# A change to a kernel

A Trainium2 kernel in raw Bass. Each change is traced through the code before it is run; then its result is given, and at the end why.

## The inputs

From the reference program:

~~~python
D_MODEL = 1024
BATCH = 1
SEQ = 512
DEPTH = 1
HEAD_DIM = 128
MIX_WIDTH = D_MODEL
GDN_WIDTH = MIX_WIDTH // 2
RET_WIDTH = MIX_WIDTH - GDN_WIDTH
GDN_HEADS = GDN_WIDTH // HEAD_DIM
RET_HEADS = RET_WIDTH // HEAD_DIM
SHORT_CONV = 4
FFN_CONV = 3
D_FF = ((8 * D_MODEL // 3 + 255) // 256) * 256
CHUNK = 64
RET_ROPE_BASE = 10000.0
EPS = 1e-6
IN_SPLITS = (GDN_WIDTH, GDN_WIDTH, GDN_WIDTH, GDN_WIDTH, GDN_HEADS, GDN_HEADS,
             RET_WIDTH, RET_WIDTH, RET_WIDTH, RET_WIDTH)
IN_COLS = 4 * GDN_WIDTH + 2 * GDN_HEADS + 4 * RET_WIDTH
DEPTH_2 = 2
N_MIXERS = 3
HEAD_DIM_2 = 64
BLOCK = 128
D_FF_2 = 4 * D_MODEL
A_HEADS = D_MODEL // HEAD_DIM_2
A_GROUPS = ((128, 1, 6), (512, 4, 5), (2048, 16, 5))
B_HEADS = D_MODEL // (2 * HEAD_DIM_2)
C_HEADS = D_MODEL // HEAD_DIM_2
C_KV_HEADS = 4
C_GROUP = C_HEADS // C_KV_HEADS
GRID_W = 64
ROPE_THETA = 10000.0
AXIS_ROPE_DIM = HEAD_DIM_2 // 2
NUM_BUCKETS = 32
REL_MAX_DISTANCE = 1024
REL_BIAS_HEADS = A_HEADS
def setup_inputs(seed=0):
    out = dict(first_inputs(seed))
    for name, value in second_inputs(seed + 1).items():
        if name != "x":
            out[name + "_2"] = value
    return out
def setup_inputs(seed=0):
    import zlib
    import numpy as np
    out = dict(_drawn_inputs(seed))
    spreads = {}
    factors = {'gdn_norm_w': 5.841,
     'mlp_norm_w': 3.957,
     'norm_mix_g_2': 4.802,
     'norm_final_g_2': 8.258,
     'b_lambda_2': 5.019,
     'b_subln_g_2': 45.772,
     'norm_mlp_g_2': 3.367}
    for name, (base, spread) in spreads.items():
        noise = np.random.default_rng([zlib.crc32(name.encode()), seed]).standard_normal(out[name].shape)
        drawn = base * np.exp(spread * noise) if base else spread * noise
        out[name] = __import__('jax').numpy.asarray(drawn.astype(out[name].dtype))
    for name, factor in factors.items():
        out[name] = (out[name] * factor).astype(out[name].dtype)
    return out
~~~

## The kernel

This version passes the check below. Parts that the changes do not touch are left out, as marked.

~~~python
import math
from contextlib import ExitStack
import numpy as np
import concourse.bass as bass
from concourse import mybir
F32 = mybir.dt.float32
F32R = mybir.dt.float32r
ALU = mybir.AluOpType
ACT = mybir.ActivationFunctionType
AX_X = mybir.AxisListType.X
P = 128
SEQ = 512
D = 1024
KD = D // P
TOK = SEQ // P
EPS = 1e-6
FAR = 1e30
GDN_HEADS = 4
RET_HEADS = 4
# ... lines 20 to 24 left out
HEADS = 16
HD = 64
BUCKETS = 32
DIFF_HEADS = 8
LAMBDA_INIT = 0.8 - 0.6 * math.exp(-0.3)
GROUPS = ((1, 6), (4, 5), (16, 5))
SIDE = 64
GC = 256
UNIT = KD * GC
def t5_bucket(rel):
    half = BUCKETS // 2
    exact = half // 2
    n = np.abs(rel)
    nf = np.maximum(n, 1).astype(np.float32)
# ... lines 39 to 56 stand in the diff
for _name, _n in CONST_PARTS:
    CONST_AT[_name] = (CONST_COLS, _n)
    CONST_COLS += _n
ALL_COLS = CONST_COLS
for _name, _n in LATE_PARTS:
    CONST_AT[_name] = (ALL_COLS, _n)
    ALL_COLS += _n
FIRST_CONSTS = 3 * P + 1
def shape_constants():
    c = np.zeros((P, ALL_COLS), np.float32)
    def put(name, a):
        at, n = CONST_AT[name]
        c[:, at:at + n] = np.asarray(a, np.float64).reshape(P, n)
    i, j = np.arange(P)[:, None], np.arange(P)[None, :]
    put("ident", i == j)
# ... lines 72 to 81 left out
    put("turn", turn)
    lev = np.zeros((P, LEVELS * P))
    row, pair = i % SIDE, np.arange(SIDE)[None, :]
    lev[:, 0:SIDE] = (row % 2 == 1) & (pair == row - 1)
    lev[:, SIDE:2 * SIDE] = row == pair
    for n in range(1, LEVELS - 1):
        q = np.arange(SIDE // 2)[None, :]
        lev[:, P + (n - 1) * SIDE // 2:P + n * SIDE // 2] = row >> n == 2 * (q >> n)
    put("levels", lev)
    angle = np.repeat(1.0 / (np.float32(10000.0) ** np.linspace(0.0, 1.0, P // 2, dtype=np.float32)), 2)
    phase = angle[:, None].astype(np.float32) * np.arange(SEQ, dtype=np.float32)[None, :]
    put("cos", np.cos(phase.astype(np.float64)))
    put("sin", np.sin(phase.astype(np.float64)))
    gap = np.arange(SEQ)[None, :] - np.arange(P)[:, None]
    dec = np.zeros((P, RET_HEADS, SEQ))
# ... lines 97 to 112 stand in the diff
    put("fold_mask", np.concatenate([i % 4 == k, i // 32 == k], 1))
    put("eps", np.full((P, 1), EPS))
    return c
NEAR_STARTS = ((0, 64), (-64, 64), (-64, 0))
# ... lines 117 to 122 left out
PAR_N = 0
# ... lines 124 to 128 left out
PART_OF = [next(i for i, (a, b) in enumerate(PARTS_IN) if a <= f < b) for f in range(KD)]
LAST_IN = len(PARTS_IN) - 1
def laid_out(inputs):
    x = inputs["x"][0].T.reshape(KD, P, SEQ)
    rows = [inputs[n].reshape(-1, P) for n in ("gdn_conv_w", "attn_norm_w", "mlp_norm_w", "final_norm_w", "norm_mix_g_2",
# ... lines 134 to 144 stand in the diff
    def __init__(self, weights, kt, upg, cols, step, iters):
        self.laid = len(weights.shape) == 4
# ... lines 147 to 149 left out
        self.u0, self.g0 = Projection.units, Projection.groups
        Projection.units += self.per * iters
        Projection.groups += len(cols) * iters
        self.norm = False
def build(nc, t, out):
# ... lines 155 to 158 left out
    def sb(name, shape, dt=F32):
        return ctx.enter_context(nc.sbuf_tensor(name, shape, dt))
# ... lines 161 to 163 left out
    with ctx:
        hT = sb("hT", [P, KD, SEQ])
        raw = sb("raw", [P, 2, UNIT])
        w_hi = sb("w_hi", [P, 2, UNIT], F32R)
        w_lo = sb("w_lo", [P, 2, UNIT], F32R)
        consts = sb("consts", [P, CONST_COLS])
        par = sb("par", [P, PAR_N])
        ffn_w = sb("ffn_w", [P, FFN_CONV_ROWS])
        scratch = sb("scratch", [P, KD, SEQ])
# ... lines 173 to 179 stand in the diff
            at, n = CONST_AT[name]
            v = consts[:, at:at + n]
            return v
        ident, upper, ones = const("ident"), const("upper"), const("ones")
        mean_head, mean_model = const("mean_head"), const("mean_model")
        eps = const("eps")
        def par_col(name, n=0):
            return par[:, PAR_AT[name] + n:PAR_AT[name] + n + 1]
        def tiles_of(v):
            return [v[:, k, :] for k in range(v.shape[1])]
        _, x_rows = region(("x_behind", [P, KD, SEQ], F32), ("x_rows", [P, TOK, D], F32))
# ... lines 191 to 194 left out
            ("g_A", [P, TOK, 4, P], F32), ("g_kd", [P, TOK, 4, P], F32), ("g_X", [P, TOK, 4, P], F32), ("g_rp", [P, TOK, SEQ], F32),
            ("proj", [P, 32, SEQ], F32), ("g_u", [P, 4, P], F32), ("g_S", [P, 4, P], F32), ("g_small", [P, 14, 16], F32))
# ... lines 197 to 204 stand in the diff
            ("a_pT", [P, 4, SEQ], F32))
        spent = CONST_AT["turn"][0]
        a_vn = consts[:, spent:spent + 15 * P].rearrange("p (c d) -> p c d", c=5)
        a_vc = consts[:, spent + 15 * P:spent + 27 * P].rearrange("p (c d) -> p c d", c=4)
# ... lines 209 to 219 stand in the diff
        MIX_ORDER = tuple(range(8))
        ATT_HI, ATT_LO = tiles_of(ff_hi)[8:16], tiles_of(ff_lo)[0:8]
        N_HI, N_LO, FF_HI, FF_LO = (tiles_of(v) for v in (n_hi, n_lo, ff_hi, ff_lo))
        a_cls = scratch[:, 0:2, :].rearrange("p a s -> p (a s)")[:, 0:5 * P].rearrange("p (h k) -> p h k", h=5)
        a_far = scratch[:, 1:3, :].rearrange("p a s -> p (a s)")[:, P:6 * P].rearrange("p (h k) -> p h k", h=5)
# ... lines 225 to 230 left out
        b_s = scratch[:, :, :].rearrange("p (a j) s -> p a j s", j=2)
        g_eR = scratch[:, 0:4, :].rearrange("p c (h d) -> p c h d", h=4)
        g_T, g_Y = (scratch[:, 2 * i:2 * i + 2, :].rearrange("p a (c h d) -> p (a c) h d", c=2, h=4) for i in range(2))
        HALVES = (slice(0, SIDE), slice(SIDE, P))
# ... lines 235 to 239 left out
        r_model, r_head = r_cols[:, 0:TOK], r_cols[:, TOK:TOK + 8 * TOK]
# ... lines 241 to 256 left out
        norm_sq, norm_six, norm_two, norm_r, norm_hi, norm_lo = (
            sem(n) for n in ("norm_sq", "norm_six", "norm_two", "norm_r", "norm_hi", "norm_lo"))
# ... lines 259 to 263 left out
        def at(name):
            if name not in stages:
                stages[name] = sem(name)
            return stages[name]
        w_in, w_out = t["w_units"], t["w_out"][0]
        w_up, w_down = t["w_up"][0], t["w_down"][0]
# ... lines 270 to 279 left out
        UNIT_KINDS = (((0, 0), (1, 0), (2, 0), (0, 1), (1, 1), (2, 1), (0, 2), (1, 2), (0, 3), (1, 3), (2, 2), (2, 3)),
                      ((0, 0), (1, 0), (2, 0), (0, 1), (1, 1), (2, 1), (0, 2), (1, 2), (0, 3), (1, 3), (2, 2), (2, 3)))
        p_qkvs, p_o, p_in, p_dn = [], [], [], []
# ... lines 283 to 292 left out
        for ph in residual_from.values():
            ph.norm = True
        p_qkv = p_qkvs[1]
# ... lines 296 to 301 left out
        A_KEYS = [((1, 4, 7, 9)[tile // 2], tile % 2 == 1) for tile, _ in A_PAIRS]
# ... lines 303 to 305 left out
        A_TURNED = {56: 0, 63: 1, 66: 2, 82: 3, 90: 4, 97: 5, 110: 6, 142: 7, 147: 8, 187: 9}
        A_VALUES = {58: 0, 67: 1, 82: 2, 88: 3, 106: 4, 122: 5, 123: 6, 185: 7, 187: 8}
        A_STAGED = {51: (0, 0), 52: (0, 1), 57: (0, 2), 97: (1, 0), 99: (1, 1), 103: (1, 2), 178: (2, 0), 179: (2, 1),
                    181: (2, 2), 186: (3, 0)}
        A_HIGH = {19: 1, 26: 2, 43: 3, 63: 4, 83: 5, 90: 6, 113: 7, 132: 8, 148: 9, 167: 10, 170: 11}
        A_LOW = {32: 2, 58: 3, 69: 4, 86: 5, 100: 6, 118: 7, 130: 8, 144: 9, 175: 10, 179: 11}
        A_IN_PLACE = {29: 0, 44: 1}
        A_GROUPS = {176: 0}
        A_SPREAD = {179: 0}
# ... lines 315 to 365 left out
        AFTER_KS = {1: [("rv", c) for c in range(TOK)], 2: [("ro", 0)], 3: [("ro", 1)]}
# ... lines 367 to 373 stand in the diff
            ring += [(name, c) for c in range(TOK)]
        ring += [("rot", n) for n in range(4)]
        ring += [("A0", c) for c in range(TOK)]
        for n in range(1, LEVELS):
            ring += [("P", n, c) for c in range(TOK)] + LEVEL_BESIDE.get(n, []) + [("Z", n, c) for c in range(TOK)]
            if n < LEVELS - 1:
                ring += [("T", n, c) for c in range(TOK)]
        for c in range(TOK):
            ring += ([("ks", c)] if c else []) + AFTER_KS.get(c, []) + [("u", c)] + [("rs", c, j) for j in range(TOK)]
            ring += ([("ds", c)] if c < TOK - 1 else []) + [("o", c)]
        ring += [("ro", 2), ("ro", 3), ("rms", 0)] + [("rms_b", n) for n in range(4)] + [("rms", 1)]
        ring += [("rms_b", n) for n in range(4, 8)]
        ring += norm_ring(1)
        ring += [("norm", 2), ("norm_b", 2), ("norm_b", 3)]
# ... lines 388 to 425 left out
        def ring_slot(key):
            i, before = ring_place[key]
            return bank[i], ring_free[i], before
        def ring_group(pe, key):
            b, free, before = ring_slot(key)
            if before:
                pe.wait_ge(free, before)
            return b
        def ring_filled(ins):
            ins.then_inc(ring_ready, 1)
        def ring_read(eng, key):
            b, free, before = ring_slot(key)
            eng.wait_ge(ring_ready, ring_at[key] + 1)
            return b
        def ring_done(eng, ins, key):
            b, free, before = ring_slot(key)
            ins.then_inc(free, 1)
            eng.wait_ge(free, before + 1)
# ... lines 444 to 457 left out
        def own_dve(dve, ins):
            own(dve, ins, d_own)
# ... lines 460 to 467 left out
        PARTS = ((0, 4), (4, 6), (6, 8))
        NORM = {n: i for i, n in enumerate((0, 1, 2, 4, 5, 6, 7))}
        ADDED = {n: i for i, n in enumerate((0, 1, 4, 5, 6, 7))}
# ... lines 471 to 473 left out
        def done(eng, ins, what, value):
            ins.then_inc(what, 1)
            eng.wait_ge(what, value)
# ... lines 477 to 479 left out
        ab = g_small[:, 12:14, :].rearrange("p a (c e) -> p (a c) e", e=8)
# ... lines 481 to 484 left out
        def over(v, n):
            return v.unsqueeze(1).broadcast_to([v.shape[0], n, v.shape[1]])
# ... lines 487 to 495 left out
        def weight_loads(sp, ph):
            def round_(it, first):
                for j in range(1 if first else 0, ph.per):
                    g, q = divmod(j, ph.upg)
                    if not first or j >= 2:
                        sp.wait_ge(lo_ready, it * ph.per + ph.u0 + j - 1)
# ... lines 502 to 528 left out
        def _(sp):
# ... lines 530 to 539 left out
        def level_rows(n):
            at0 = P + (n - 1) * SIDE // 2
            return const("levels")[:, at0:at0 + SIDE // 2]
        def mixer_pool(pool):
# ... lines 544 to 555 left out
            pool.wait_ge(w_used, p_ret[3].u0 + 2)
# ... lines 557 to 566 left out
            pool.wait_ge(ring_ready, ring_at[("ro", RET_HEADS - 1)] + 1)
            pool.dma_start(hT[:, 0:4, :], t["x_tiles"][:, 0:4, :]).then_inc(at("x_loaded_again"), 16)
        table = t["bias_table"]
        def shifts(row, at0, n):
            return bass.AP(tensor=table.tensor, offset=row * RB_COLS + at0, ap=[[1, P], [1, n]])
        def norm_pool(pool, n):
            two, i = scratch[:, 0:2, :], ADDED[n]
            pool.wait_ge(norm_sq, 3 * NORM[n] + 1)
            done(pool, pool.tensor_tensor(two, two, scratch[:, 2:4, :], ALU.add), at("norm_four"), i + 1)
            pool.wait_ge(norm_sq, 3 * NORM[n] + 2)
            done(pool, pool.tensor_tensor(two, two, scratch[:, 4:6, :], ALU.add), at("norm_pairs"), i + 1)
            pool.tensor_tensor(scratch[:, 0, :], scratch[:, 0, :], scratch[:, 1, :], ALU.add).then_inc(norm_six, 1)
        def shifts_of(row, rows, at0, n):
# ... lines 580 to 602 stand in the diff
            for h in range(DIFF_HEADS):
                if h >= 2:
                    ring_taken(pool, ("bs", 4 * (h - 2) + 3, 1))
                for j in range(2):
                    pool.dma_start(b_bias[:, h % 2, j, :], shifts(2 * h + j, RB1, 896)).then_inc(at("b_bias%d" % (h % 2)), 16)
        @block.gpsimd
        def _(pool):
            pool.wait_ge(w_loaded[1], 16)
# ... lines 611 to 620 stand in the diff
            norm_pool(pool, 1)
            pool.wait_ge(at("bias_stored"), 16)
# ... lines 623 to 633 left out
        def project(pe, ph, hi, lo, tiles_ready=None, norm=None, pairs_ready=None, order=range(KD), between=None, begun=0):
            def three(j, g, tile, k, src, start, final):
                return products(proj_bank[2 * g + tile], j, tile, k, hi[src], lo[src], start, final)
            def round_(it, by_tile):
                for g in range(2):
                    pe.wait_ge(bank_free, it * 2 + ph.g0 + g + 1)
                    for q in range(ph.upg):
                        j = g * ph.upg + q
                        first = by_tile and ph.u0 + j == 0
# ... lines 643 to 647 left out
                        else:
                            pe.wait_ge(lo_ready, it * ph.per + ph.u0 + j + 1)
# ... lines 650 to 683 left out
                        if by_tile and j == 0 and norm:
                            norm_sums(pe, norm)
# ... lines 686 to 693 left out
            elif ph.iters > begin:
                with pe.Fori(begin, ph.iters) as it:
                    round_(it, False)
        def norm_sums(pe, n):
# ... lines 698 to 725 stand in the diff
            b = ring_group(pe, key)
            for k, n in enumerate(tiles):
                ins = one_head_sums(pe, b, k, squares(n), ready, n, weight)
            ring_filled(ins)
# ... lines 730 to 734 left out
        def four_transposes(pe, key, src):
            b = ring_group(pe, key)
            for i in range(4):
                ins = nc.tensor.transpose(b[:, i * P:(i + 1) * P], src(i), ident)
            ring_filled(ins)
# ... lines 740 to 904 left out
        def output(pe, ph, unit, k, hi, lo, ready):
            if k == 0:
                pe.wait_ge(bank_free, ph.g0 + unit + 1)
                pe.wait_ge(lo_ready, ph.u0 + unit + 1)
# ... lines 909 to 918 left out
        def keys(v, group, part):
# ... lines 920 to 932 left out
        def layer_a_tensor(pe):
            ph = p_qkvs[0]
            for step in range(A_STEPS):
                u, tile, k = step // (2 * KD), step // KD % 2, step % KD
                attention_a_parts(pe, step)
                if step % (2 * KD) == 0:
                    pe.wait_ge(lo_ready, ph.u0 + u + 1)
# ... lines 940 to 945 left out
                elif k == 0:
                    if u <= 2:
                        pe.wait_ge(bank_free, ph.g0 + u + 1)
                    elif tile == 0:
                        pe.wait_ge(at("a_tile0"), u)
                    else:
                        pe.wait_ge(bank_free, ph.g0 + u + 2)
# ... lines 953 to 961 stand in the diff
            for unit, k in A_OUT:
                if (unit, k) == (0, 1):
                    values_staged(pe, 3, 1)
                elif (unit, k) == (1, 0):
# ... lines 966 to 970 left out
                elif (unit, k) == (0, 2):
                    shares_spread(pe, 2)
                elif (unit, k) == (0, 3):
                    weighted_values(pe, 10)
            project(pe, p_o[0], ATT_HI, ATT_LO, begun=1)
        def attention_a_parts(pe, step):
            if step in A_SCORES:
# ... lines 978 to 980 left out
                if second:
                    pe.wait_ge(bank_free, p_qkvs[0].g0 + u + 3)
# ... lines 983 to 1013 left out
        def values_staged(pe, r, part):
            if part == 0:
                pe.wait_ge(*((at("a_tile0"), 12) if r == 3 else (bank_free, p_qkvs[0].g0 + (2, 5, 10)[r] + 3)))
# ... lines 1017 to 1020 left out
        def weighted_values(pe, n):
# ... lines 1022 to 1028 left out
            for k, (i, c) in enumerate(a_parts(n)):
                for e, (group, hh) in enumerate(a_heads(n)):
                    v, first = ((a_vn, 0), (a_vc, 6), (a_vb, 10))[group]
                    cols = (2 * tile + e - first) * HD
                    near = group == 0
# ... lines 1034 to 1040 left out
        def layer_b_tensor(pe):
            ph = p_qkv
            for step in range(B_STEPS):
                u, tile, k = step // (2 * KD), step // KD % 2, step % KD
                attention_b_parts(pe, step)
                if step % (2 * KD) == 0:
                    pe.wait_ge(lo_ready, ph.u0 + u + 1)
# ... lines 1048 to 1099 left out
        def output_b(pe, unit, k):
            ph = p_o[1]
            if k == 0:
                pe.wait_ge(lo_ready, ph.u0 + unit + 1)
# ... lines 1104 to 1148 left out
        def head_values(pe, head, chunks):
# ... lines 1150 to 1156 left out
            if chunks[-1] == TOK - 1:
                ring_filled(ins)
        @block.tensor
        def _(pe):
            project(pe, p_conv, N_HI, N_LO, (norm_lo, 0), 0)
            pe.wait_ge(at("ab_lo"), 1)
            b = ring_group(pe, ("ab",))
            for k in range(KD):
                nc.tensor.matmul(b[0:16, :], ab_both[:, k, :], n_hi[:, k, :], start=k == 0, stop=False)
                ins = nc.tensor.matmul(b[0:8, :], ab_hi[:, k, :], n_lo[:, k, :], start=False, stop=k == KD - 1)
            ring_filled(ins)
# ... lines 1168 to 1174 stand in the diff
                for c in range(TOK):
# ... lines 1176 to 1181 stand in the diff
            decay_rows(pe)
            project(pe, p_ret[0], N_HI, N_LO, between=lambda: unit_lengths(pe, 0))
# ... lines 1184 to 1203 left out
            pe.wait_ge(norm_two, ADDED[7] + 1)
# ... lines 1205 to 1207 left out
            pe.wait_ge(norm_sq, 3 * NORM[7] + 4)
# ... lines 1209 to 1214 left out
        def split_hi(act, v0, s, it=0, per=0):
            act.wait_ge(w_loaded[s], it * (8 * per) + 16 * (v0 // 2 + 1))
            if v0 >= 2:
                act.wait_ge(w_used, it * per + v0 - 1)
            act.activation(w_hi[:, s, :], raw[:, s, :], ACT.Copy).then_inc(hi_ready, 1)
            act.wait_ge(hi_ready, it * per + v0 + 1)
        def split_lo(dve, v0, s, it=0, per=0):
            dve.wait_ge(hi_ready, it * per + v0 + 1)
            dve.tensor_tensor(w_lo[:, s, :], raw[:, s, :], w_hi[:, s, :].bitcast(F32), ALU.subtract).then_inc(lo_ready, 1)
            dve.wait_ge(lo_ready, it * per + v0 + 1)
# ... lines 1225 to 1251 left out
        def rounds(eng, ph, mine, own_per, split, group, early=None, between=None, leave=False):
# ... lines 1253 to 1273 left out
        def group_tile(eng, ph, it, g, tile):
            if tile == 0:
                eng.wait_ge(tile0_ready, it * 2 + ph.g0 + g + 1)
            else:
                eng.wait_ge(w_used, it * ph.per + ph.u0 + (g + 1) * ph.upg)
# ... lines 1279 to 1287 left out
        def input_weight(n, f):
            if n == 2:
                return both_w[:, f:f + 1]
            name, w0 = {0: ("attn_norm", 0), 1: ("mlp_norm", 0), 4: ("mlp_g", 0), 5: ("mix_g", KD), 6: ("mlp_g", KD)}[n]
# ... lines 1292 to 1295 left out
        def norm_scalar(act, n):
            ph = residual_from.get(n)
            if ph:
                own_splits(act, ph, split_hi)
            if n == 0:
                first_inputs_scalar(act)
            for part, (a, b) in enumerate(PARTS) if n else ():
                if part == 1:
                    next_split(act, n, split_hi, 0)
# ... lines 1305 to 1311 left out
                act.wait_ge(consts_loaded, 16)
            own_act(act, act.activation(act_mark[:, :], eps, ACT.Sqrt))
            if n:
                next_split(act, n, split_hi, 1)
            if n == 2:
                ring_taken(act, ("norm", 2))
                done(act, act.activation(r_cols[:, 0:2 * TOK], r_cols[:, 0:2 * TOK], ACT.Sqrt), at("two_roots"), 1)
                return
            b = ring_read(act, ("norm", n))
            ring_done(act, act.activation(r_model, b[:, 0:TOK], ACT.Sqrt, bias=eps), ("norm", n))
        def first_inputs_scalar(act):
# ... lines 1323 to 1325 left out
            for i, (f, end) in enumerate(PARTS_IN):
                high(f)
                first_split_hi(act, i)
                if end > f + 1:
# ... lines 1330 to 1362 left out
        def last_norm_vector(dve):
# ... lines 1364 to 1372 left out
            for f in (6, 7):
# ... lines 1374 to 1380 left out
                if f == 6:
                    dve.wait_ge(norm_six, ADDED[7] + 1)
                    dve.wait_ge(norm_sq, 3 * NORM[7] + 3)
                    done(dve, dve.tensor_tensor(scratch[:, 0, :], scratch[:, 0, :], scratch[:, 6, :], ALU.add), norm_two, ADDED[7] + 1)
            b = ring_read(dve, ("norm", 7))
            ring_done(dve, dve.tensor_reduce(r_model, b[:, 0:2 * TOK].rearrange("p (x c) -> p c x", x=2), AX_X, ALU.add), ("norm", 7))
# ... lines 1387 to 1393 left out
        def norm_vector(dve, n):
# ... lines 1395 to 1397 left out
            if ph:
                own_splits(dve, ph, split_lo)
            if n:
                low(*PARTS[0])
                residual_group(dve, ph, ph.iters - 1, 0)
                low(*PARTS[1])
                next_split(dve, n, split_lo, 0)
                residual_group(dve, ph, ph.iters - 1, 1)
                low(*PARTS[2])
            else:
                first_inputs_vector(dve)
                two = scratch[:, 0:2, :]
                dve.wait_ge(norm_sq, 1)
                done(dve, dve.tensor_tensor(two, two, scratch[:, 2:4, :], ALU.add), at("norm_four"), 1)
                dve.wait_ge(norm_sq, 2)
# ... lines 1413 to 1434 stand in the diff
            b = ring_read(dve, ("norm_b", 3))
# ... lines 1436 to 1445 left out
        rn2 = scratch[:, 6:8, :]
# ... lines 1447 to 1715 left out
        def _(act):
            act.dma_start(par[:, :], t["params"]).then_inc(params_loaded, 16)
# ... lines 1718 to 1760 left out
            act.wait_ge(norm_r, NORM[7] + 1)
# ... lines 1762 to 1797 left out
            ring_done(dve, dve.tensor_copy(ab_rows, b[0:16, :]), ("ab",))
        def gate_inputs(dve):
            b = ring_read(dve, ("ab_turned",))
            ring_done(dve, dve.tensor_reduce(ab, b[:, 0:64].rearrange("p (c w e) -> p c e w", w=2, e=8), AX_X, ALU.add), ("ab_turned",))
# ... lines 1802 to 1815 left out
            ring_done(dve, dve.tensor_copy(g_small[:, 5:7, :].rearrange("p a c -> p (a c)"), b[:, 0:32]), ("gc",))
# ... lines 1817 to 1853 left out
        def turned_vector(dve, tiles, add=True):
# ... lines 1855 to 1957 left out
        def copies(dve, ph, tile0, between=None, leave=False, after=None):
# ... lines 1959 to 1996 left out
        def layer_a_vector(dve):
            ph = p_qkvs[0]
            def taken_tile(u, tile):
                kind, r = UNIT_KINDS[0][u]
                if tile == 0:
                    dve.wait_ge(tile0_ready, ph.g0 + u + 1)
                else:
                    dve.wait_ge(w_used, ph.u0 + u + 1)
# ... lines 2005 to 2012 left out
                src, roots = (bass.AP(tensor=v.tensor, offset=v.offset + (SEQ - 1 if kind else 0), ap=[v.ap[0]] + turn)
                              for v in (src, roots))
                if kind:
# ... lines 2016 to 2025 left out
            def scores(n):
# ... lines 2027 to 2034 stand in the diff
                    b = ring_read(dve, ("s", n, e))
                    for k, i in enumerate(tiles):
                        if group == 0:
                            bias = a_near[:, hh, 0 if i == 0 else 2 if i == TOK - 1 else 1, :]
                        else:
                            bias = (a_cls, a_far)[group - 1][:, hh, :]
                        ins = dve.tensor_tensor_reduce(a_s[:, 2 * (n % 2) + e, k * w:(k + 1) * w], b[:, k * w:(k + 1) * w], bias, 1.0,
                                                       -FAR, ALU.add, ALU.max, accum_out=stat_m[:, group, i, hh:hh + 1])
# ... lines 2043 to 2069 left out
                own_dve(dve, dve.tensor_tensor(groups, groups, const("one_of_heads").unsqueeze(2).broadcast_to([P, 3, 4]), ALU.mult))
# ... lines 2071 to 2091 left out
            def scaled(n):
                ring_taken(dve, ("pv", n))
                for g, rows, last in (((0, slice(0, P), n == 2),) if n < 3 else ((1, slice(0, P), False),) if n < 5 else
# ... lines 2095 to 2098 left out
                    if last:
                        own_dve(dve, ins)
# ... lines 2101 to 2109 left out
            for step in range(A_STEPS):
                u, off = divmod(step, 2 * KD)
                if u == 1 and off == 0:
                    own_dve(dve, dve.memset(a_stat[:, 0:72], -FAR))
                    own_dve(dve, dve.memset(a_stat[:, 72:144], 1.0))
                    taken_tile(0, 0)
                    split_lo(dve, ph.u0 + 2, 0)
                    taken_tile(0, 1)
                elif u and off % KD == 0:
                    taken_tile((step - 1) // (2 * KD), 1 - off // KD)
                if step in A_SCORED:
# ... lines 2121 to 2144 left out
        def layer_b_vector(dve):
            ph = p_qkv
            sums, neg_lam, sub = b_small[:, 40:42], b_small[:, 42:43], b_small[:, 43:44]
            def taken_tile(u, tile):
                kind, r = UNIT_KINDS[1][u]
                if tile == 0:
                    dve.wait_ge(tile0_ready, ph.g0 + u + 1)
                else:
                    dve.wait_ge(w_used, ph.u0 + u + 1)
# ... lines 2154 to 2251 left out
        def _(dve):
            done(dve, dve.memset(b_mark[:, :], 0.0), marks_ready, 1)
            dve.memset(g_S[:, :, :], 0.0).then_inc(bank_free, 2)
            dve.memset(g_u[:, :, :], 0.0).then_inc(ff_lo_ready, 1)
            dve.wait_ge(bank_free, 2)
# ... lines 2257 to 2265 stand in the diff
            def scaled(it, g):
                for tile in range(2):
# ... lines 2268 to 2273 left out
            def conv(it, g):
                for tile in range(2):
                    n = 2 * g + tile
                    dve.wait_ge(at("conv_y"), it * 4 + n + 1)
                    for back in (1, 2, 3):
                        w = par[:, bass.ds(it * 4 + PAR_AT["gdn_conv"] + (3 - back) * 12 + n, 1)]
                        y = proj[:, bass.ds(it * 4 + n, 1), back:SEQ]
                        ins = dve.scalar_tensor_tensor(y, taken[:, n, 0:SEQ - back].unsqueeze(1), w, y, ALU.mult, ALU.add)
                        if back < 3 or tile == 0:
                            own_dve(dve, ins)
                done(dve, ins, at("conv_done"), it * 2 + g + 1)
# ... lines 2285 to 2297 stand in the diff
            copies(dve, p_ret[0], 16, lambda: length_reciprocals(dve, 0))
            length_reciprocals(dve, 1)
# ... lines 2300 to 2323 left out
            for c in range(TOK):
                b = ring_read(dve, ("y", TOK + c))
                ring_done(dve, dve.tensor_scalar(x_rows[:, c, SEQ:2 * SEQ], b[:, :], r_model[:, c:c + 1], None, ALU.mult), ("y", TOK + c))
def kernel(**inputs):
# ... lines 2328 to 2332 left out
    arrays = {f"in_{n}": _np.ascontiguousarray(inputs[n]) for n in INPUTS}
    arrays.update({f"in_{n}": _np.ascontiguousarray(a) for n, a in laid_out(inputs).items()})
# ... lines 2335 to 2337 left out
    for name, a in arrays.items():
        tensors[name[3:]] = nc.dram_tensor(name, a.shape, _mybir.dt.from_np(a.dtype), kind="ExternalInput").ap()
    tensors["bias_table"] = nc.dram_tensor("bias_table", (HEADS, RB_COLS), _mybir.dt.float32, kind="Internal").ap()
# ... lines 2341 to 2345 stand in the diff
~~~

## The check

Each version is built for the chip and then run in the instruction-level simulator with its race detector on. The run must end, and the outputs must be finite and agree with the reference within bounds. A version can fail by a data race, a semaphore race, a deadlock, NaN or inf, wrong values, a read of memory that it has not written, or a refusal by the build. The simulator fills memory that was never written with NaN and refuses most reads of bytes that still belong to an earlier tile. The race detector takes semaphore waits and drains, with what follows from them, as order. Queue order serves between TensorE's matmuls and transposes, except in the row-tile case below; on another engine it does not order a compute instruction's write after an earlier compute instruction's read, whatever the distance. It also counts as data races, when nothing orders them, two engines on one PSUM bank and 32-partition quadrant, reads included; two matmuls from different row tiles of one tiling mode into one bank and quadrant; and two Pool instructions in which different Q7 cores both read or both write the same 16 partitions, the cores being counted from each operand's start partition. A wait on an engine's compute instruction covers its earlier compute instructions. Most reads of SBUF or PSUM bytes last written under another tensor's name are refused, padding included.

## Change 1, to the kernel above

~~~diff
--- before.py
+++ after.py
@@ -39,18 +39,31 @@
     large = exact + (np.log(nf / np.float32(exact)) / np.float32(math.log(1024 / exact))
                      * np.float32(half - exact)).astype(np.int32)
     return np.where(rel > 0, half, 0) + np.where(n < exact, n, np.minimum(large, half - 1))
-RB1, RB4, RB_COLS = 0, 1024, 1536
+RB1, RB4, RBN, RB_COLS = 0, 1024, 1280, 1664
+RB_PARTS = ((0, 512), (512, 1024), (1024, 1536), (1536, 1664))
+MASKS = 3
 def bias_one_hot():
     rel = np.zeros(RB_COLS, np.int64)
     rel[RB1:RB1 + 1023] = 511 - np.arange(1023)
     rel[RB4:RB4 + 255] = 4 * (127 - np.arange(255))
-    return (t5_bucket(rel)[None, :] == np.arange(BUCKETS)[:, None]).astype(np.float32)
+    rel[RBN:RBN + 383] = 191 - np.arange(383)
+    masks = np.zeros((MASKS, RB_COLS))
+    masks[0, RBN:RBN + 383] = np.where(np.abs(191 - np.arange(383)) <= SIDE, 0.0, -FAR)
+    apart = 127 - np.arange(255)
+    masks[1, RB4:RB4 + 255] = np.where(np.abs(apart) <= SIDE, 0.0, -FAR)
+    masks[2, RB4:RB4 + 255] = np.where(apart % 4 == 0, 0.0, -FAR)
+    hot = t5_bucket(rel)[None, :] == np.arange(BUCKETS)[:, None]
+    return np.concatenate([hot, masks], 0).astype(np.float32)
+def bias_weights(rel_bias):
+    first = np.cumsum([0] + [n for _, n in GROUPS])
+    heads = np.arange(HEADS)[None, :]
+    takes = (heads >= first[:3, None]) & (heads < first[1:, None])
+    return np.concatenate([rel_bias.reshape(BUCKETS, HEADS), takes.astype(rel_bias.dtype)], 0)
 MIXER_RING = ("kt", "vt", "A0", "P", "Z", "T", "ks", "u", "o", "ds", "rv", "rs", "ro")
 LEVELS = 7
 CONST_PARTS = [("ident", P), ("mean_model", P), ("ones", P), ("eps", 1), ("upper", P), ("mean_head", P), ("far_upper", P),
                ("far_lower", P), ("turn", P), ("levels", LEVELS * P), ("cos", SEQ), ("sin", SEQ),
-               ("ret_decay", RET_HEADS * SEQ), ("mask_near", 3 * 2 * P), ("mask_class", P), ("mask_far", P),
-               ("one_of_heads", 3)]
+               ("ret_decay", RET_HEADS * SEQ), ("one_of_heads", 3)]
 LATE_PARTS = [("fold", P), ("fold_mask", 2 * TOK)]
 CONST_AT = {}
 CONST_COLS = 0
@@ -97,16 +110,6 @@
     for h in range(RET_HEADS):
         dec[:, h] = np.where(gap >= 0, (1.0 - 2.0 ** (-5.0 - h)) ** np.maximum(gap, 0), 0.0) * P ** -0.5
     put("ret_decay", dec)
-    near = np.zeros((P, 3, 2, P))
-    for kind, deltas in enumerate(NEAR_STARTS):
-        for half, delta in enumerate(deltas):
-            rel = delta + 127 - j - i
-            near[:, kind, half] = np.where(np.abs(rel) <= SIDE, 0.0, -FAR)
-    near[:, 0, 1, 64:] = -FAR
-    near[:, 2, 1, 64:] = -FAR
-    put("mask_near", near)
-    put("mask_class", np.where(np.abs(127 - j - i) <= SIDE, 0.0, -FAR))
-    put("mask_far", np.where((127 - j - i) % 4 == 0, 0.0, -FAR))
     put("one_of_heads", np.ones((P, 1)) * np.array([1.0 / n for _, n in GROUPS]))
     put("fold", i % 32 == j // 4)
     k = np.arange(TOK)[None, :]
@@ -134,11 +137,12 @@
                                                "norm_mlp_g_2", "norm_final_g_2", "gdn_norm_w", "b_subln_g_2")]
     rows += [np.repeat(inputs[n].reshape(-1, 1), P, 1) for n in ("gdn_a_log", "gdn_dt_bias")]
     taps = inputs["mlp_conv_w"].reshape(FFN_CONV_ROWS, P)
-    w_in = inputs["w_in"][0]
+    w_in, rel_bias = inputs["w_in"][0], bias_weights(inputs["rel_bias_2"])
     w_units = np.concatenate([w_in[:, :2048], w_in[:, 2056:]], 1).reshape(KD, P, -1, GC)
     w_ab = w_in[:, 2048:2056].reshape(KD, P, 8)
     return {"x_tiles": x.transpose(1, 0, 2), "params": np.concatenate(rows, 0).T, "ffn_taps": taps.T,
-            "w_units": w_units.transpose(1, 2, 0, 3), "w_ab": w_ab.transpose(1, 0, 2)}
+            "w_units": w_units.transpose(1, 2, 0, 3), "w_ab": w_ab.transpose(1, 0, 2),
+            "bias_weights": rel_bias}
 class Projection:
     units = 0
     groups = 0
@@ -173,7 +177,7 @@
         rstd = sb("rstd", [P, SEQ])
         r_cols = sb("r_cols", [P, TOK + 8 * TOK])
         both_w = sb("both_w", [P, KD])
-        two_sums = sb("two_sums", [P, KD, 2])
+        two_sums = sb("two_sums", [P, KD])
         b_mark = sb("b_mark", [P, 2])
         act_mark = sb("act_mark", [P, 1])
         def const(name, shape=None):
@@ -197,8 +201,8 @@
         g_m, g_dT = (hT[:, 4 * i:4 * i + 4, :].rearrange("p c (h d) -> p c h d", h=4) for i in range(2))
         _, ab_raw, ab_both, one_hot, rel_bias, bias_rows = region(
             ("early_behind", [P, (2 * KD + 24) * SEQ], F32), ("ab_raw", [P, KD, 8], F32), ("ab_both", [P, KD, 16], F32R),
-            ("one_hot", [BUCKETS, RB_COLS], F32),
-            ("rel_bias", [BUCKETS, HEADS], F32), ("bias_rows", [HEADS, RB_COLS], F32))
+            ("one_hot", [BUCKETS + MASKS, RB_COLS], F32),
+            ("rel_bias", [BUCKETS + MASKS, HEADS], F32), ("bias_rows", [HEADS, RB_COLS], F32))
         _, a_q, a_k, a_near, a_vb, a_stage, a_pT = region(
             ("a_behind", [P, 2 * KD * SEQ], F32), ("a_q", [P, KD, SEQ], F32), ("a_k", [P, KD, SEQ], F32),
             ("a_near", [P, 6, 3, 2 * P], F32), ("a_vb", [P, 4, 3 * P], F32), ("a_stage", [P, 2, SEQ], F32),
@@ -209,11 +213,12 @@
         a_fold = consts[:, spent + 27 * P:spent + 28 * P]
         a_stat = consts[:, spent + 28 * P:spent + 28 * P + 344]
         a_s = scratch[:, 4:8, :]
+        weighted_sq = a_stage[:, 0, :]
         _, b_q, b_k, b_v, b_bias, b_stage, b_lam, b_small = region(
             ("n_behind", [P, 2 * KD * SEQ], F32), ("b_q", [P, KD, SEQ], F32), ("b_k", [P, KD, SEQ], F32),
             ("b_v", [P, DIFF_HEADS, TOK, P], F32), ("b_bias", [P, 2, 2, 896], F32), ("b_stage", [P, 2, SEQ], F32),
             ("b_lam", [P, 4, HD], F32), ("b_small", [P, 48], F32))
-        late = CONST_AT["levels"][0]
+        late = spent
         b_at = consts[:, late:late + 8 * SEQ].rearrange("p (h k s) -> p h k s", h=2, k=TOK)
         MIX_HI = [ff_hi[:, 4 + n, :] for n in range(4)] + [ff_lo[:, 8 + n, :] for n in range(4)]
         MIX_LO = [ff_hi[:, 8 + n, :] for n in range(4)] + [ff_lo[:, 4 + n, :] for n in range(4)]
@@ -367,7 +372,7 @@
         def norm_ring(n):
             return [("norm", n), ("norm_b", n)]
         ring = []
-        ring += norm_ring(0) + [("ab",), ("bias", 0), ("bias", 1), ("ab_turned",), ("bias", 2), ("gc",)]
+        ring += norm_ring(0) + [("ab",), ("bias", 0), ("bias", 1), ("ab_turned",), ("bias", 2), ("bias", 3), ("gc",)]
         ring += [("R", c) for c in range(TOK)]
         ring += [("l2", 0), ("l2", 1)] + [("l2_b", n) for n in range(8)]
         for name in ("gram", "qk"):
@@ -580,23 +585,19 @@
             return bass.AP(tensor=table.tensor, offset=row * RB_COLS + at0, ap=[[1, P], [RB_COLS, rows], [1, n]])
         def attention_a_pool(pool):
             group_left(pool, p_down[1], 3)
+            for n, kind in enumerate((0, 2)):
+                done(pool, pool.memset(a_near[:, :, kind, P + SIDE:2 * P], -FAR), at("a_edges"), n + 1)
             for kind in range(3):
                 for half in range(2):
-                    d = NEAR_STARTS[kind][half]
-                    pool.dma_start(a_near[:, :, kind, half * P:half * P + P], shifts_of(0, 6, RB1 + 384 - d, P)).then_inc(at("a_bias"), 16)
-            pool.wait_ge(at("a_bias"), 16 * 6)
-            near = a_near[:, :, :, :].rearrange("p h k c -> p h (k c)")
-            for n, v in enumerate((near[:, 0:2], near[:, 2:6])):
-                done(pool, pool.tensor_tensor(v, v, over(const("mask_near"), v.shape[1]), ALU.add), at("a_masked"), n + 1)
+                    at0 = RBN + SIDE - NEAR_STARTS[kind][half]
+                    keys = P if kind == 1 or half == 0 else SIDE
+                    pool.dma_start(a_near[:, :, kind, half * P:half * P + keys], shifts_of(0, 6, at0, keys)).then_inc(at("a_bias"), 16)
             ring_taken(pool, ("norm", 2))
             pool.dma_start(a_cls, shifts_of(6, 5, RB4, P)).then_inc(at("a_bias"), 16)
             pool.dma_start(a_far, shifts_of(11, 5, RB4, P)).then_inc(at("a_bias"), 16)
             for name, dst in (("fold", a_fold), ("fold_mask", fold_mask)):
                 c0, n = CONST_AT[name]
                 pool.dma_start(dst, t["consts"][:, c0:c0 + n]).then_inc(at("fold_loaded"), 16)
-            pool.wait_ge(at("a_bias"), 16 * (6 + 2))
-            for n, (v, m) in enumerate(((a_cls, "mask_class"), (a_far, "mask_far"))):
-                done(pool, pool.tensor_tensor(v, v, over(const(m), 5), ALU.add), at("a_masked"), n + 3)
         def attention_b_pool(pool):
             group_left(pool, p_dn[1], 3)
             pool.dma_start(b_lam[:, :, :], t["b_lambda_2"][0].partition_broadcast(P)).then_inc(at("lam_loaded"), 16)
@@ -611,10 +612,10 @@
             pool.dma_start(ab_raw[:, :, :], t["w_ab"]).then_inc(ab_loaded, 16)
             pool.wait_ge(w_loaded[0], 32)
             pool.dma_start(one_hot[:, :], t["one_hot"]).then_inc(at("bias_in"), 16)
-            pool.dma_start(rel_bias[:, :], t["rel_bias_2"]).then_inc(at("bias_in"), 16)
+            pool.dma_start(rel_bias[:, :], t["bias_weights"]).then_inc(at("bias_in"), 16)
             pool.dma_start(consts[:, FIRST_CONSTS:CONST_COLS], t["consts"][:, FIRST_CONSTS:CONST_COLS]).then_inc(rest_loaded, 16)
             pool.dma_start(ffn_w[:, :], t["ffn_taps"]).then_inc(at("ffn_taps_loaded"), 16)
-            for n in range(RB_COLS // SEQ):
+            for n in range(len(RB_PARTS)):
                 ring_taken(pool, ("bias", n))
             pool.dma_start(t["bias_table"], bias_rows[:, :]).then_inc(at("bias_stored"), 16)
             mixer_pool(pool)
@@ -698,28 +699,23 @@
             b = ring_group(pe, ("norm", n))
             if n == 0:
                 pe.wait_ge(consts_loaded, 16)
-            pe.wait_ge(norm_six, ADDED[n] + 1)
             pe.wait_ge(norm_two, ADDED[n] + 1)
             for c in range(TOK):
-                for f in (0, 6):
-                    ins = nc.tensor.matmul(b[:, c:c + 1], scratch[:, f, c * P:(c + 1) * P], mean_model[:, 0:1],
-                                           start=f == 0, stop=f == 6)
+                ins = nc.tensor.matmul(b[:, c:c + 1], scratch[:, 0, c * P:(c + 1) * P], mean_model[:, 0:1], start=True, stop=True)
             ring_filled(ins)
         def norm_spread(pe, n):
             pe.wait_ge(norm_r, NORM[n] + 1)
             spread(pe, ("norm_b", n), r_model, 0)
             if n == 2:
                 spread(pe, ("norm_b", 3), r_head, 0)
-        def two_sums_of(pe, c):
-            b = ring_slot(("norm", 2))[0]
-            if c == 0:
-                ring_group(pe, ("norm", 2))
-                pe.wait_ge(norm_sq, 3 * NORM[2] + 3)
-            for f in range(KD):
-                ins = nc.tensor.matmul(b[:, 2 * c:2 * c + 2], scratch[:, f, c * P:(c + 1) * P], two_sums[:, f, :],
-                                       start=f == 0, stop=f == KD - 1)
-            if c == TOK - 1:
-                ring_filled(ins)
+        def two_sums_of(pe):
+            b = ring_group(pe, ("norm", 2))
+            pe.wait_ge(at("two_summed"), 1)
+            for c in range(TOK):
+                nc.tensor.matmul(b[:, c:c + 1], scratch[:, 0, c * P:(c + 1) * P], mean_model[:, 0:1], start=True, stop=True)
+                ins = nc.tensor.matmul(b[:, TOK + c:TOK + c + 1], weighted_sq[:, c * P:(c + 1) * P], mean_model[:, 0:1],
+                                       start=True, stop=True)
+            ring_filled(ins)
         def spread(pe, key, r, n):
             four_transposes(pe, key, lambda c: r[:, 4 * n + c:4 * n + c + 1].broadcast_to([P, P]))
         def head_sums(pe, key, squares, ready, tiles, weight):
@@ -953,9 +949,9 @@
                 ins = products(proj_bank[2 * (u == 1) + tile], u, tile, k, N_HI[k], N_LO[k], k == 0, k == KD - 1)
                 if k == KD - 1:
                     ins.then_inc(w_used if tile else tile0_ready, 1)
-                if u == 1 and tile == 0 and k % 2 == 1:
-                    two_sums_of(pe, k // 2)
-                elif u == 1 and (tile, k) == (1, 1):
+                if u == 1 and (tile, k) == (0, 5):
+                    two_sums_of(pe)
+                elif u == 1 and (tile, k) == (0, 7):
                     norm_spread(pe, 2)
             shares_turned(pe, 10)
             pe.wait_ge(bank_free, ph.g0 + 11 + 3)
@@ -1168,7 +1164,8 @@
             pe.wait_ge(at("bias_in"), 32)
             def bias_products(n):
                 b = ring_group(pe, ("bias", n))
-                ring_filled(nc.tensor.matmul(b[0:HEADS, :], rel_bias[:, :], one_hot[:, n * SEQ:(n + 1) * SEQ], start=True, stop=True))
+                c0, c1 = RB_PARTS[n]
+                ring_filled(nc.tensor.matmul(b[0:HEADS, 0:c1 - c0], rel_bias[:, :], one_hot[:, c0:c1], start=True, stop=True))
             def gates_turned():
                 b = ring_group(pe, ("ab_turned",))
                 ring_taken(pe, ("ab",))
@@ -1176,6 +1173,7 @@
                     ins = nc.tensor.transpose(b[:, 16 * c:16 * c + 16], ab_rows[:, c * P:(c + 1) * P], ident[0:16, 0:16])
                 ring_filled(ins)
                 bias_products(2)
+                bias_products(3)
             bias_products(0)
             bias_products(1)
             project(pe, p_gate, N_HI, N_LO, between=gates_turned)
@@ -1413,22 +1411,39 @@
                 done(dve, dve.tensor_tensor(two, two, scratch[:, 4:6, :], ALU.add), at("norm_pairs"), 1)
                 done(dve, dve.tensor_tensor(scratch[:, 0, :], scratch[:, 0, :], scratch[:, 1, :], ALU.add), norm_six, 1)
             if n == 2:
+                weighted_squares(dve, 0, 5)
                 next_split(dve, n, split_lo, 1)
+                two_sums_vector(dve)
                 two_norms_vector(dve)
                 return
             dve.wait_ge(norm_sq, 3 * NORM[n] + 3)
-            done(dve, dve.tensor_tensor(scratch[:, 6, :], scratch[:, 6, :], scratch[:, 7, :], ALU.add), norm_two, ADDED[n] + 1)
+            own_dve(dve, dve.tensor_tensor(scratch[:, 6, :], scratch[:, 6, :], scratch[:, 7, :], ALU.add))
+            dve.wait_ge(norm_six, ADDED[n] + 1)
+            done(dve, dve.tensor_tensor(scratch[:, 0, :], scratch[:, 0, :], scratch[:, 6, :], ALU.add), norm_two, ADDED[n] + 1)
             if n:
                 next_split(dve, n, split_lo, 1)
             ring_taken(dve, ("norm", n))
             done(dve, dve.reciprocal(r_model, r_model), norm_r, NORM[n] + 1)
             b = ring_read(dve, ("norm_b", n))
             ring_done(dve, dve.tensor_copy(rstd[:, :], b[:, :]), ("norm_b", n))
+        def weighted_squares(dve, a, b):
+            for f in range(a, b):
+                dve.wait_ge(norm_sq, 3 * NORM[2] + 1 + sum(f >= end for _, end in PARTS))
+                if f == 0:
+                    ins = dve.tensor_scalar(weighted_sq, scratch[:, f, :], two_sums[:, f:f + 1], None, ALU.mult)
+                else:
+                    ins = dve.scalar_tensor_tensor(weighted_sq, scratch[:, f, :], two_sums[:, f:f + 1], weighted_sq, ALU.mult, ALU.add)
+                own_dve(dve, ins)
+        def two_sums_vector(dve):
+            weighted_squares(dve, 5, KD)
+            two = scratch[:, 0:2, :]
+            for f in (2, 4, 6):
+                own_dve(dve, dve.tensor_tensor(two, two, scratch[:, f:f + 2, :], ALU.add))
+            done(dve, dve.tensor_tensor(scratch[:, 0, :], scratch[:, 0, :], scratch[:, 1, :], ALU.add), at("two_summed"), 1)
         def two_norms_vector(dve):
             b = ring_read(dve, ("norm", 2))
-            mean = b[:, 0:2 * TOK].rearrange("p (c n) -> p n c", n=2)
-            own_dve(dve, dve.tensor_scalar(r_model, mean[:, 0, :], EPS, None, ALU.add))
-            ring_done(dve, dve.scalar_tensor_tensor(r_head[:, 0:TOK], r_model, EPS, mean[:, 1, :], ALU.mult, ALU.add), ("norm", 2))
+            own_dve(dve, dve.tensor_scalar(r_model, b[:, 0:TOK], EPS, None, ALU.add))
+            ring_done(dve, dve.scalar_tensor_tensor(r_head[:, 0:TOK], r_model, EPS, b[:, TOK:2 * TOK], ALU.mult, ALU.add), ("norm", 2))
             dve.wait_ge(at("two_roots"), 1)
             r = r_cols[:, 0:2 * TOK]
             done(dve, dve.reciprocal(r, r), norm_r, NORM[2] + 1)
@@ -2027,8 +2042,11 @@
                 tile, tiles = A_PAIRS[n]
                 nt = len(tiles)
                 w = SEQ // nt
-                if n in (0, 2, 6, 8):
-                    dve.wait_ge(at("a_masked"), {0: 1, 2: 2, 6: 3, 8: 4}[n])
+                if n == 0:
+                    dve.wait_ge(at("a_edges"), 2)
+                    dve.wait_ge(at("a_bias"), 16 * 6)
+                elif n == 6:
+                    dve.wait_ge(at("a_bias"), 16 * (6 + 2))
                 if n >= 2:
                     dve.wait_ge(ring_ready, ring_at[("pt", n - 2, 1)] + 1)
                 for e, (group, hh) in enumerate(a_heads(n)):
@@ -2257,9 +2275,7 @@
             dve.wait_ge(params_loaded, 16)
             norm_vector(dve, 0)
             w0, w1 = PAR_AT["final_norm"], PAR_AT["mix_g"]
-            own_dve(dve, dve.memset(two_sums[:, :, 0], 1.0 / D))
-            own_dve(dve, dve.scalar_tensor_tensor(two_sums[:, :, 1], par[:, w0:w0 + KD], 1.0 / D, par[:, w0:w0 + KD],
-                                                  ALU.mult, ALU.mult))
+            own_dve(dve, dve.tensor_tensor(two_sums[:, :], par[:, w0:w0 + KD], par[:, w0:w0 + KD], ALU.mult))
             done(dve, dve.tensor_tensor(both_w[:, :], par[:, w0:w0 + KD], par[:, w1:w1 + KD], ALU.mult), at("weights_multiplied"), 1)
             dve.wait_ge(at("ab_hi"), 1)
             done(dve, dve.tensor_tensor(ab_lo, ab_raw[:, :, :], ab_hi.bitcast(F32), ALU.subtract), at("ab_lo"), 1)
@@ -2285,13 +2301,14 @@
             rounds(dve, p_conv, d_own, 10, split_lo, conv, scaled)
             gate_rows(dve)
             def bias_taken(n):
-                b = ring_read(dve, ("bias", n))
-                ring_done(dve, dve.tensor_copy(bias_rows[:, n * SEQ:(n + 1) * SEQ], b[0:HEADS, :]), ("bias", n))
+                b, (c0, c1) = ring_read(dve, ("bias", n)), RB_PARTS[n]
+                ring_done(dve, dve.tensor_copy(bias_rows[:, c0:c1], b[0:HEADS, 0:c1 - c0]), ("bias", n))
             bias_taken(0)
             bias_taken(1)
             def gates():
                 gate_inputs(dve)
                 bias_taken(2)
+                bias_taken(3)
                 gates_vector(dve)
             copies(dve, p_gate, 12, gates, after=lambda: decay_sums(dve))
             decays_vector(dve)
@@ -2341,5 +2358,5 @@
     out = nc.dram_tensor("out_0", (1, SEQ, D), _mybir.dt.float32, kind="ExternalOutput").ap()
     build(nc, tensors, out)
     return _run(nc, [arrays], core_ids=[0]).results[0]["out_0"]
-INPUTS = ["w_out", "w_up", "w_down", "rel_bias_2",
+INPUTS = ["w_out", "w_up", "w_down",
           "a_w_qkv_2", "a_w_o_2", "b_w_qkv_2", "b_lambda_2", "b_w_o_2", "mlp_w_in_2", "mlp_w_out_2"]
~~~

### Trace

1. The diff in order.
- Bias table: RBN=1280, RB_COLS=1664, RB_PARTS, three mask rows in `bias_one_hot`, and `bias_weights`.
- Constants: three mask parts are dropped, so later offsets move.
- `laid_out` gives `bias_weights`.
- `two_sums` becomes [P, KD]; `one_hot` and `rel_bias` get 35 partitions; `weighted_sq` is a_stage[:, 0, :]; `late = spent`.
- Ring: ("bias", 3) is added.
- `attention_a_pool`: two memsets are added (sem a_edges), the masking adds go, and so do both Pool waits on a_bias.
- Pool loads: `bias_weights`, and four bias ring waits.
- PE: `norm_sums` is one matmul per chunk, `two_sums_of` is rewritten, and `norm_spread(pe, 2)` moves to step 23.
- DVE: sums in `norm_vector`, `weighted_squares`, `two_sums_vector`, `two_norms_vector`, waits in `scores`, `two_sums`, and `bias_taken`.
- INPUTS loses rel_bias_2.

2. Are the table indices the same? The old near index is 384-d+p+j, so rel = 511-384+d-p-j = 127+d-p-j. The new one is 64-d+p+j, so rel = 191-64+d-p-j, which is equal. For d=64 the first column is RBN+0; for d=-64 the last is RBN+128+254 = RBN+382, inside the 383. RB4+254 = 1278 is below RBN. Layer B reads at most 127+895 = 1022. All indices hold.

3. Do the masks reach the right heads? `first` = [0,6,11,16], so `takes` is (3,16) and the weights are (35,16), matching `rel_bias`. Head 0 takes mask 0 only, head 6 mask 1, head 11 mask 2. A zero weight times -1e30 is zero and finite. Elsewhere the masks are 0, so layer B's RB1 columns are untouched.

4. Bias matmuls: parts are 512, 512, 512 and 128 columns, each within one bank. PE fills ab_turned, bias 2, bias 3; the ring lists ab_turned, bias 2, bias 3, gc; DVE reads in that order. All 1664 columns of `bias_rows` are written before the Pool store, which waits on four ring entries.

5. Constants from turn on: 128+896+512+512+2048 = 4096, then one_of_heads at 4096..4098. `b_at` takes exactly 4096 columns from turn, so it ends where one_of_heads begins and stays inside `consts`. The a_ views end at 28*128+344 = 3928, also short of it. The early region ends at 20480+64+128+1664+16+1664 = 24016 words, under the a_ region's 25600. No growth of the total from it.

6. `norm_vector`: DVE adds 6 and 7, waits for norm_six at ADDED[n]+1, and adds plane 6 into plane 0. For n=0 DVE itself raised norm_six to 1; for n=1 Pool raises it to 2 after its last add. PE then waits on norm_two and reads only plane 0. Each column is a single start-and-stop matmul, so the clearing of bits in the bank loses no partial sum. Good.

7. `weighted_squares`: 3*NORM[2] = 6. f=0..3 waits for 7, f=4 and 5 for 8, f=6 and 7 for 9, matching PARTS. Two sums: planes 0:2 take 2:4, 4:6 and 6:8, then fold, all with own_dve between. `two_sums` holds w squared and mean_model supplies the division. PE waits two_summed at step 21 and fills 8 columns; DVE reads 0:4 and 4:8. Could step 23 hang? norm_r needs two_roots from ScalarE, which needs only the ring entry DVE frees. No later PE instruction is required. `weighted_sq` lies in a_stage, from which PE's first staging is at step 51. No fault seen there.

8. Edges: the memsets write a_near[:, :, 0 or 2, 192:256]. The half-1 DMAs for those kinds write 128:192, so they are disjoint, and together they cover all columns. They follow the same group_left as the DMAs. DVE waits a_edges at 2. Closed.

9. What replaces the Pool waits on a_bias? Before, `pool.wait_ge(at("a_bias"), 16 * 6)` stood between the six near DMAs and the two into a_cls and a_far. Now Pool issues six DMAs with `.then_inc(at("a_bias"), 16)`, then `ring_taken(pool, ("norm", 2))`, then two more DMAs incrementing the same a_bias. The total is 128. DVE in scores(0) does `dve.wait_ge(at("a_bias"), 16 * 6)` and then reads `a_near`.

10. Does anything hold the seventh DMA back until the first six have landed? Pool's a_edges waits come before the DMAs. ring_taken waits for DVE's read of the norm 2 bank in `two_norms_vector`, and neither that read, nor PE's two sums, nor ScalarE's squares depends on a_bias. So near DMAs may still be in flight when a_cls is issued.

11. Can DVE reach its 96 wait while the later DMAs run? scores(0) follows `two_norms_vector` in DVE order, and that is the very event that releases Pool. Suppose five near DMAs are complete (80) and the sixth is at 0: a_cls adds 16 and the count is 96. The wait passes with one slice of a_near unwritten. Does one Pool queue order them? The Trainium skill's DMA page says completion is not ordered between DMAs, even on one queue, and that two DMAs in flight on one semaphore let a lower threshold pass on the later one's increments. It asks for one semaphore per in-flight slot. The question ends as a fault.

12. Does the n==6 wait cure it? It asks 128, the full total, so it is exact for a_cls and a_far, but it comes after scores(0) has read a_near. The 96 wait is ambiguous.

13. Weighing: arithmetic, ring, space and norm paths hold. The one fault is the 96 threshold on a_bias, which increments of eight unordered DMAs can meet. A detector of semaphore ordering should report it whatever values this schedule yields; the unordered a_near read is its consequence and ranks behind it. The forecast is a semaphore race.

Verdict before the run: it fails with a semaphore race (chance of passing: 10 in 100).

### Result

The version failed with a semaphore race.

~~~text
SemaphoreRace: DVE (I-11960) waits for semaphore $160 a_bias >= 96, which can be met by Pool (I-752) (incremented it to 16), Pool (I-753) (incremented it to 32), Pool (I-754) (incremented it to 48), Pool (I-755) (incremented it to 64), Pool (I-756) (incremented it to 80), Pool (I-757) (incremented it to 96) and also by Pool (I-754) (incremented it to 48), Pool (I-755) (incremented it to 64), Pool (I-756) (incremented it to 80), Pool (I-757) (incremented it to 96), Pool (I-759) (incremented it to 112), Pool (I-760) (incremented it to 128): on hardware the wait may pass after either.
~~~

## Trying a fix

Step 11 found this fault. On a_bias, DVE I-11960 is the wait for 96 in scores(0); Pool I-752 to I-757 are the near loads, and I-759 and I-760 those into a_cls and a_far. The second set in the message replaces I-752 and I-753 with those last two.

~~~diff
--- before.py
+++ after.py
@@ -594,4 +594,5 @@
                     pool.dma_start(a_near[:, :, kind, half * P:half * P + keys], shifts_of(0, 6, at0, keys)).then_inc(at("a_bias"), 16)
             ring_taken(pool, ("norm", 2))
+            pool.wait_ge(at("a_bias"), 16 * 6)
             pool.dma_start(a_cls, shifts_of(6, 5, RB4, P)).then_inc(at("a_bias"), 16)
             pool.dma_start(a_far, shifts_of(11, 5, RB4, P)).then_inc(at("a_bias"), 16)
~~~

Pool issues the a_cls and a_far loads only after all six near increments, so those two are ordered after everything that the 96 counts. The wait for 128 is the full total. The six loads are already issued, so no cycle arises, and no semaphore is added; the masking adds stay gone. What remains is a fault that the first one hid, likely in the weighted_sq plane, the moved norm_spread or the wider b_at. Chance of passing: 82 in 100.

The patched version passed the check.

The run confirms that the 96 is now unambiguous and that no hidden fault shows in the simulator; the patched version was not run on a chip. The patch cures the fault with more order than the data need: the `a_cls`, `a_far` and fold loads lose their overlap with the near loads, and one removed Pool wait returns. A separate semaphore for the `a_cls` and `a_far` loads, with the wait at n == 6 moved to it, would avoid both. The forecast's "wider b_at" is false: `b_at` keeps `8 * SEQ` columns and only starts earlier, at `spent`.

## Why change 1 failed

The deciding rule is on the Trainium skill's DMA page: DMAs in flight that share a semaphore can meet a threshold before the earlier one has landed. An increment outside the count is safe when it is ordered after the wait, or after the increments that the wait counts. The older kernel gave that order with Pool's own wait for the six near loads, and DVE waited on `a_masked` instead of `a_bias`. On a chip the failing version could add stale `a_near` bytes as bias (not run).

The trace in hindsight. Step 11 decided it, on the facts of steps 9 and 10, which hold. Its example, five near loads plus one later load, is one mix; the message prints another, four near loads plus both later ones. Step 12 rightly found that the wait for 128 comes too late to help. The claim in step 7 about the staging of `a_stage` rests on left-out lines. The message says nothing of the norm, ring or table paths; that the patched version passed, with those lines as the change left them, bears them out in the simulator.

To carry over. When a change removes a wait that stood between two batches of DMAs on one semaphore, check every wait for less than the total: the later batch's increments may meet it unless they are ordered after that wait or after the increments that it counts.
